# A change to a kernel

A Trainium2 kernel in raw Bass. Each change is traced through the code before it is run; then its result is given, and at the end why.

## The inputs

From the reference program:

~~~python
D_MODEL = 1024
BATCH = 1
SEQ = 512
DEPTH = 1
GRID_W = 64
MLA_HEADS = 8
MLA_NOPE = 64
MLA_ROPE = 32
MLA_V = 64
MLA_QK = MLA_NOPE + MLA_ROPE
Q_LORA = 256
KV_LORA = 128
MLA_WIDTH = MLA_HEADS * MLA_V
ROPE_THETA = 10000.0
Q_BLOCK = 128
NA_HEADS = 8
NA_DH = 64
NA_WIDTH = NA_HEADS * NA_DH
NA_KR_MAX = 8
NA_KC = 16
MIX_WIDTH = MLA_WIDTH + NA_WIDTH
OFF_CQ = 0
OFF_CKV = OFF_CQ + Q_LORA
OFF_KPE = OFF_CKV + KV_LORA
OFF_NA = OFF_KPE + MLA_ROPE
IN_COLS = OFF_NA + 3 * NA_WIDTH
N_GROUPS = 4
EXPERTS_PER_GROUP = 4
N_EXPERTS = N_GROUPS * EXPERTS_PER_GROUP
TOP_K_IN_GROUP = 2
D_EXPERT = 256
EPS = 1e-6
kernel_name = 'hybrid_mla_natten_hiermoe_encoder'
_drawn_inputs = setup_inputs
def setup_inputs(seed: int = 0) -> dict:
    key = jax.random.key(seed)
    ks = jax.random.split(key, 24)
    L, D = DEPTH, D_MODEL
    f32 = jnp.float32
    def nrm(k, shape, scale):
        return jax.random.normal(k, shape, f32) * scale
    def gain(k, shape):
        return 1.0 + 0.05 * jax.random.normal(k, shape, f32)
    return {
        'x': jax.random.normal(ks[0], (BATCH, SEQ, D), f32),
        'g_mix_norm': gain(ks[1], (L, D)),
        'w_in': nrm(ks[2], (L, D, IN_COLS), D ** -0.5),
        'g_q_a': gain(ks[3], (L, Q_LORA)),
        'w_q_b': nrm(ks[4], (L, Q_LORA, MLA_HEADS * MLA_QK), Q_LORA ** -0.5),
        'g_kv_a': gain(ks[5], (L, KV_LORA)),
        'w_kv_b': nrm(ks[6], (L, KV_LORA, MLA_HEADS * (MLA_NOPE + MLA_V)), KV_LORA ** -0.5),
        'g_mla_q': gain(ks[7], (L, MLA_QK)),
        'g_mla_k': gain(ks[8], (L, MLA_QK)),
        'g_na_q': gain(ks[9], (L, NA_DH)),
        'g_na_k': gain(ks[10], (L, NA_DH)),
        'na_rpb': nrm(ks[11], (L, NA_HEADS, 2 * NA_KR_MAX - 1, 2 * NA_KC - 1), 0.1),
        'g_mla_out': gain(ks[12], (L, MLA_WIDTH)),
        'g_na_out': gain(ks[13], (L, NA_WIDTH)),
        'w_out': nrm(ks[14], (L, MIX_WIDTH, D), MIX_WIDTH ** -0.5),
        'g_ffn_norm': gain(ks[15], (L, D)),
        'w_router_group': nrm(ks[16], (L, D, N_GROUPS), D ** -0.5),
        'b_router_group': nrm(ks[17], (L, N_GROUPS), 0.01),
        'w_router_expert': nrm(ks[18], (L, D, N_EXPERTS), D ** -0.5),
        'b_router_expert': nrm(ks[19], (L, N_EXPERTS), 0.01),
        'w_gate': nrm(ks[20], (L, N_EXPERTS, D, D_EXPERT), D ** -0.5),
        'w_up': nrm(ks[21], (L, N_EXPERTS, D, D_EXPERT), D ** -0.5),
        'w_down': nrm(ks[22], (L, N_EXPERTS, D_EXPERT, D), D_EXPERT ** -0.5),
    }
def setup_inputs(seed=0):
    import zlib
    import numpy as np
    out = dict(_drawn_inputs(seed))
    spreads = {}
    factors = {'b_router_group': 16.044, 'b_router_expert': 8.0}
    for name, (base, spread) in spreads.items():
        noise = np.random.default_rng([zlib.crc32(name.encode()), seed]).standard_normal(out[name].shape)
        drawn = base * np.exp(spread * noise) if base else spread * noise
        out[name] = __import__('jax').numpy.asarray(drawn.astype(out[name].dtype))
    for name, factor in factors.items():
        out[name] = (out[name] * factor).astype(out[name].dtype)
    return out
~~~

## The kernel

This version passes the check below. Parts that the changes do not touch are left out, as marked.

~~~python
import math
import numpy as np
import concourse.bass as bass
from concourse import mybir
from contextlib import ExitStack
P = 128
SEQ, D_MODEL = 512, 1024
T = SEQ // P
KD = D_MODEL // P
GRID_W = 64
ROWS = SEQ // GRID_W
TCOLS = GRID_W // T
ROPE_BASE = 10000.0
H = 8
NOPE, ROPE, DV = 64, 32, 64
QK = NOPE + ROPE
Q_LORA, KV_LORA = 256, 128
LAT = Q_LORA + KV_LORA + ROPE
DH = 64
NAW = H * DH
IN_COLS = LAT + 3 * NAW
# ... lines 22 to 33 left out
C_MIX, C_LAT, C_OUT, C_FFN = 0, 8, 11, 19
C_QG, C_KG, C_NQ, C_NK = 27, 28, 29, 30
NCOL = 31
# ... lines 37 to 53 left out
def build(nc, x, cols_d, rows_d, rope_d, rpb_d, consts_d, w_in_lat, w_in_k, w_in_q, w_in_v, w_qb, w_kvb, w_out, w_r,
# ... lines 55 to 61 left out
    with ctx:
# ... lines 63 to 65 left out
        arena = ctx.enter_context(nc.sbuf_tensor("arena", [P, 204 * KB], fp32))
# ... lines 67 to 79 left out
        kT = at(48, H, SEQ, parts=QK)
        qT = at(93, H, SEQ, parts=QK)
        w_q = at(32, KD, NAW)
        w_k = at(48, KD, NAW)
        w_v = at(64, KD, NAW)
        w_lat = at(80, KD, LAT)
        w_o = [at(32, 4, D_MODEL), at(64, 4, D_MODEL)]
        q_sb = at(124, T, H, QK)
        k_sb = at(80, T, H, QK)
        wqb_sb = at(93, 2, H * QK)
        wkvb_sb = at(99, H * (NOPE + DV))
        lat = at(103, T, LAT)
        latT = at(110, 3, SEQ)
# ... lines 93 to 95 left out
        naq = at(147, T, NAW)
        nak = at(155, T, NAW)
        nav = at(163, T, NAW)
# ... lines 99 to 143 left out
        cols = sm(NCOL)
# ... lines 145 to 172 left out
        bank = [ctx.enter_context(nc.psum_tensor(f"bank{i}", [P, 512], fp32)) for i in range(8)]
        TPB = [bank[0], bank[1]]
# ... lines 175 to 182 left out
        s_id, s_cols, s_rows, s_rope = sem("identity_in"), sem("cols_in"), sem("rows_in"), sem("rope_in")
        s_x = [sem(f"x_in{t}") for t in range(T)]
        s_win = [sem(f"w_in_in{g}") for g in range(4)]
        s_wlat = sem("w_lat_first_half_in")
# ... lines 187 to 189 left out
        s_sqx, s_tp = sem("x_squared"), sem("transposed")
        s_tpe = [sem("bank0_read_by_dve"), sem("bank1_read_by_dve")]
        s_tpa = [sem("bank0_read_by_act"), sem("bank1_read_by_act")]
        s_mm, s_mme = sem("projected"), sem("projection_read")
# ... lines 194 to 223 left out
        MU = T * H
        PAIRS = MU // 2
        SIDE_A = {9: ("nak", 0, 0), 10: ("nak", 2, 0), 11: ("naq", 0, 0), 13: ("naq", 2, 0)}
        SIDE_B = {4: ("ms", 0, 0), 8: ("ms", 0, 1), 9: ("nak", 1, 0), 10: ("nak", 3, 0), 11: ("naq", 1, 0),
# ... lines 228 to 231 left out
        order += [("lat", t, 0) for t in range(T)]
# ... lines 233 to 240 left out
        turn = {key: n for n, key in enumerate(order)}
        BY_ACT = ("k", "q", "nak", "naq")
        def bank_read(p):
            kind, t, h = order[p]
            if kind in ("nap", "p"):
                u = (MU if kind == "nap" else 0) + t * H + h
                return s_PT[u % 2], u // 2 + 1
            act = kind in BY_ACT
            same = [k[0] not in ("nap", "p") and (k[0] in BY_ACT) == act for k in order[p % 2:p + 1:2]]
            return (s_tpa if act else s_tpe)[p % 2], sum(same)
        roots = [("x", t) for t in range(T)] + [("lat", 0)] + [("qk", t) for t in range(T)] + [("nak", 0), ("naq", 0)]
        roots += [("oa", t) for t in range(T)] + [(w, t) for t in range(T) for w in ("ob", "x1")]
        root = {key: n for n, key in enumerate(roots)}
        dve_roots = [("lat", 0)] + [("qk", t) for t in range(T)] + [("nak", 0), ("naq", 0)]
        products = [("lat", t) for t in range(T)] + [("nak", 0), ("nak", 1)]
        products += [(w, t) for t in range(T) for w in ("q0", "q1", "kv0", "kv1")]
        products += [("nak", 2), ("nak", 3)] + [("naq", t) for t in range(T)] + [("nav", t) for t in range(T)]
        product = {key: n for n, key in enumerate(products)}
        NAV = product["nav", 0]
        def mme_after(i):
            return sum(2 if w in ("kv0", "kv1") else 1 for w, _ in products[:i + 1])
        def product_bank(i):
            return bank[2 + i % 4] if i < NAV else bank[6 + i % 2]
# ... lines 264 to 267 left out
        group = {key: n for n, key in enumerate(groups)}
# ... lines 269 to 307 left out
        def _(sp):
            sp.dma_start(x_sb[:, 0, :], x[0]).then_inc(s_x[0], 16)
            for half, ready in enumerate((s_wlat, s_win[0])):
# ... lines 311 to 314 left out
            sp.dma_start(w_k.rearrange("p k n -> p (k n)"), w_in_k).then_inc(s_win[1], 16)
            sp.dma_start(wqb_sb, w_qb.rearrange("(k p) n -> p k n", p=P)).then_inc(s_wqb, 16)
            sp.dma_start(wkvb_sb, w_kvb).then_inc(s_wkvb, 16)
            sp.dma_start(w_q.rearrange("p k n -> p (k n)"), w_in_q).then_inc(s_win[2], 16)
            sp.dma_start(w_v.rearrange("p k n -> p (k n)"), w_in_v).then_inc(s_win[3], 16)
# ... lines 320 to 343 left out
            sp.wait_ge(s_tp, turn["q", T - 1, 1] + 1)
# ... lines 345 to 348 left out
            sp.wait_ge(s_mm, NAV + T)
# ... lines 350 to 393 left out
        def _(pool):
# ... lines 395 to 413 left out
            def square(i, dst, src, evacs):
                pool.wait_ge(s_mme, evacs)
                if i >= 2:
                    pool.wait_ge(s_sqf, i - 1)
                nc.gpsimd.tensor_tensor(dst, src, src, ALU.mult).then_inc(s_sqr, 1)
            def flat(v):
                return v.rearrange("p a b -> p (a b)")
            def rotate_q(t):
                pool.wait_ge(s_qn, t + 1)
                rotate(nc.gpsimd, link, q_sb[:, t, :, NOPE:QK].rearrange("p h (a b c) -> p h a b c", a=2, b=2),
                       rope_cos[:, t], rope_sin[:, t], rope_tmp, H)
                pool.sem_inc(s_qr, 1)
            for t in range(T):
                square(t, sq[t % 2][:, 0:LAT], lat[:, t, :], mme_after(product["lat", t]))
            inverse_root(("lat", 0), flat(rs_lat), 3 * T)
            pool.wait_ge(s_rope, 32)
            for t in range(T):
                square(T + 2 * t, sq_qk[0], q_sb[:, t, :, :].rearrange("p h d -> p (h d)"), mme_after(product["q1", t]))
                square(T + 2 * t + 1, sq_qk[1][:, 0:512].rearrange("p (h d) -> p h d", h=H),
                       k_sb[:, t, :, 0:NOPE], mme_after(product["kv1", t]))
# ... lines 434 to 437 left out
            for w, (name, buf) in enumerate((("nak", nak), ("naq", naq))):
                for t in range(T):
                    square(3 * T + w * T + t, sq_qk[t % 2][:, 0:NAW], buf[:, t, :], mme_after(product[name, t]))
# ... lines 441 to 443 left out
            pool.wait_ge(s_tp, turn["q", T - 1, 1] + 1)
# ... lines 445 to 461 left out
            for w, (name, buf) in enumerate((("nak", nak), ("naq", naq))):
                pool.wait_ge(s_root, root[name, 0] + 1)
                for t in range(T):
                    v = buf[:, t, :].rearrange("p (h d) -> p h d", h=H)
                    nc.gpsimd.tensor_tensor(v, v, rs_na[:, w, t, :].unsqueeze(2).to_broadcast([P, H, DH]),
                                            ALU.mult).then_inc(s_nan, 1)
            def out_root(half, t):
                pool.wait_ge(*bank_read(turn["ms", half, t]))
# ... lines 470 to 525 left out
                    overflow(3)
                added(g, 1)
                added(g + 1, 0)
                add(g + 1, 1)
                add(g + 2, 0)
                added(g + 1, 1)
                added(g + 2, 0)
                add(g + 2, 1)
            added(LAST - 1, 1)
            add(LAST, 0)
            def extra_pool(g):
                added(g - 1, 0)
                add(g, 0)
                added(g, 0)
            passes(pool, extra_pool)
        @block.scalar
        def _(act):
            act.dma_start(cols, cols_d).then_inc(s_cols, 16)
            act.dma_start(rows, rows_d.to_broadcast([P, NROW])).then_inc(s_rows, 16)
            act.dma_start(rope_cos, rope_d[0]).then_inc(s_rope, 16)
            act.dma_start(rope_sin, rope_d[1]).then_inc(s_rope, 16)
            n = [0]
            def link(ins):
                n[0] += 1
                ins.then_inc(c_act, 1)
                act.wait_ge(c_act, n[0])
            for t in range(T):
                act.wait_ge(s_x[t], 16)
                nc.scalar.activation(xs[:, t, :], x_sb[:, t, :], ACT.Square, scale=D_MODEL ** -0.5,
                                     accum_out=ms_x[:, t:t + 1]).then_inc(s_sqx, 1)
            def projection(name, t, dst, width):
                i = product[name, t]
                act.wait_ge(s_root, root["x", t] + 1)
                act.wait_ge(s_mm, i + 1)
                nc.scalar.activation(dst[:, t, :], product_bank(i)[:, 0:width], ACT.Copy,
                                     scale=rs_x[:, t:t + 1]).then_inc(s_mme, 1)
            def queries_keys(t):
                i = product["q0", t]
                act.wait_ge(s_mm, i + 1)
                qf = q_sb[:, t, :, :].rearrange("p h d -> p (h d)")
                nc.scalar.copy(qf[:, 0:512], product_bank(i)[:, 0:512]).then_inc(s_mme, 1)
                act.wait_ge(s_mm, i + 2)
                nc.scalar.copy(qf[:, 512:768], product_bank(i + 1)[:, 0:256]).then_inc(s_mme, 1)
                for b in range(2):
                    act.wait_ge(s_mm, i + 3 + b)
                    src = product_bank(i + 2 + b)[:, :].rearrange("p (h c) -> p h c", h=4)
# ... lines 572 to 585 stand in the diff
                act.wait_ge(s_tp, p + 1)
                nc.scalar.activation(dst[:, :, t * P:(t + 1) * P],
                                     TPB[p % 2][:, :].rearrange("p (a b) -> p a b", a=4), ACT.Copy,
                                     scale=cols[:, col:col + 1]).then_inc(s_tpa[p % 2], 1)
            def scaled(u, probs):
                t, h = divmod(u % MU, H)
                act.wait_ge(s_rs, u + 1)
                nc.scalar.activation(probs, probs, ACT.Copy,
                                     scale=rsum[:, t % 2, u // MU, h:h + 1]).then_inc(s_ps, 1)
            def out_squares(half, t):
                act.wait_ge(s_oe, half * T + t + 1)
                act.wait_ge(s_osum, half * T + t)
                nc.scalar.activation(osq[half], OB[t % 2][:, :].rearrange("p (a b) -> p a b", a=4), ACT.Square,
                                     scale=NAW ** -0.5).then_inc(s_osq, 1)
            def last_squares(pair):
                for parity in range(2):
                    act.wait_ge(s_pv[parity], PAIRS + LAST_Q + pair + 1)
                act.wait_ge(s_osum, 2 * T - 1)
                nc.scalar.activation(osq[1][:, pair, :], OB[1][:, pair * P:(pair + 1) * P], ACT.Square,
                                     scale=NAW ** -0.5).then_inc(s_lsq, 1)
            def x1_squares(t):
                act.wait_ge(s_x1, group["b", t, 1] + 1)
                link(nc.scalar.activation(junk, x_sb[:, t, :], ACT.Square, scale=D_MODEL ** -0.5,
                                          accum_out=ms_x1[:, t:t + 1]))
                act.sem_inc(s_x1sq, 1)
            def h2_rows(t):
                act.wait_ge(s_root, root["x1", t] + 1)
                nc.scalar.activation(h2s[t][:, 0:D_MODEL], x_sb[:, t, :], ACT.Copy, scale=rs_x1[:, t:t + 1]).then_inc(s_h2s, 1)
            def top_exps(t):
                act.wait_ge(s_pick, t + 1)
                r = route[:, t, :]
                nc.scalar.activation(r[:, 68:72], r[:, 0:G], ACT.Exp, bias=r[:, 73:74],
                                     accum_out=r[:, 72:73])
                nc.scalar.activation(r[:, 74:75], r[:, 33:34], ACT.Exp, bias=r[:, 75:76]).then_inc(s_exps, 1)
            act.wait_ge(s_gc, 1)
            for t in range(T):
                projection("lat", t, lat, LAT)
            for t in range(2):
# ... lines 624 to 639 stand in the diff
                if u >= 2:
                    act.wait_ge(s_tp, turn[("p", *divmod(u - 2, H))] + 1)
                nc.scalar.activation(Pb[u % 2], SB[u % 2][:, :], ACT.Exp, bias=nmax[:, u % 2, h:h + 1],
                                     accum_out=ssum[:, t % 2, 0, h:h + 1]).then_inc(s_ex, 1)
            for e in range(PAIRS):
                s = e - 1
                if s % 4 == 0 and s > 0:
                    out_squares(0, s // 4 - 1)
                exps(2 * e)
                if s == 9:
                    act.wait_ge(s_bm, 1)
                if s in SIDE_A:
                    na_turned(*SIDE_A[s][:2])
                exps(2 * e + 1)
                for u in (2 * e, 2 * e + 1):
                    scaled(u, Pb[u % 2])
                if s in SIDE_B and SIDE_B[s][0] in BY_ACT:
                    na_turned(*SIDE_B[s][:2])
                if s % 4 == 0 and s > 0:
                    projection("nav", s // 4 - 1, nav, NAW)
            projection("nav", T - 1, nav, NAW)
            def na_exps(n_):
                t, h = divmod(n_, H)
                lo, hi = WIN[t]
                at0 = lo - P * max(t - 1, 0)
                act.wait_ge(s_mx, MU + n_ + 1)
                act.wait_ge(s_tp, turn[("nap", *divmod(n_ - 2, H)) if n_ >= 2 else ("p", T - 1, H - 2 + n_)] + 1)
                if n_ in (0, 1):
                    link(nc.scalar.memzero(Pb[n_][:, P:3 * P].rearrange("p (a b) -> p a b", a=2)[:, :, HALF:]))
                if n_ in (H, H + 1):
                    link(nc.scalar.memzero(Pb[n_ % 2][:, 0:HALF]))
                nc.scalar.activation(Pb[n_ % 2][:, at0:at0 + hi - lo], s_bias[n_ % 2][:, 0:hi - lo], ACT.Exp,
                                     bias=nmax[:, n_ % 2, h:h + 1], scale=-1.0,
                                     accum_out=ssum[:, t % 2, 1, h:h + 1]).then_inc(s_ex, 1)
            def na_scaled(n_):
                lo, hi = WIN[n_ // H]
                at0 = lo - P * max(n_ // H - 1, 0)
                scaled(MU + n_, Pb[n_ % 2][:, at0:at0 + hi - lo])
            for e in range(PAIRS):
                s = e - 1
                if s % 4 == 0:
                    out_squares(1 if s else 0, s // 4 - 1 if s else T - 1)
                if s > LAST_Q:
                    last_squares(s - LAST_Q - 1)
                for n_ in (2 * e, 2 * e + 1):
                    na_exps(n_)
# ... lines 686 to 714 left out
            def left_y(g):
# ... lines 716 to 719 left out
                nc.scalar.activation(y_sb[g % 3][:, 0:512], YR[g % 2][0][:, :], ACT.Copy,
                                     scale=tag_sb[:, g, 0:1]).then_inc(s_ya, 1)
            for g in range(LAST + 1):
                silu(g)
                if g + 4 <= LAST:
                    if g + 4 == LAST:
                        act.wait_ge(s_over, 16 * TOP * T)
                    load_x(g + 4)
                if g > 0:
                    left_y(g - 1)
            left_y(LAST)
            def extra_act(g):
                silu(g)
                left_y(g)
            passes(act, extra_act)
        @block.vector
        def _(dve):
            n = [0]
            def link(ins):
                n[0] += 1
                ins.then_inc(c_dve, 1)
                dve.wait_ge(c_dve, n[0])
            dve.wait_ge(s_cols, 16)
            link(nc.vector.tensor_scalar(cols[:, C_QG:C_QG + 1], cols[:, C_QG:C_QG + 1], QK ** -0.5, None, ALU.mult))
            nc.vector.tensor_scalar(cols[:, C_NQ:C_NQ + 1], cols[:, C_NQ:C_NQ + 1], DH ** -0.5, None,
                                    ALU.mult).then_inc(s_gc, 1)
            def with_gain(dst, key, blocks, col):
                p = turn[key]
                dve.wait_ge(s_tp, p + 1)
                nc.vector.tensor_tensor(dst, TPB[p % 2][:, 0:blocks * P].rearrange("p (a b) -> p a b", a=blocks),
                                        cols[:, col:col + blocks].unsqueeze(2).to_broadcast([P, blocks, P]),
                                        ALU.mult).then_inc(s_tpe[p % 2], 1)
            for t in range(T):
                for b in range(2):
                    with_gain(hT[:, 4 * b:4 * b + 4, t * P:(t + 1) * P], ("x", t, b), 4, C_MIX + 4 * b)
            dve.wait_ge(s_rows, 16)
            for t in range(T):
                dve.wait_ge(s_sqr, t + 1)
                for j, (a, b) in enumerate(((0, Q_LORA), (Q_LORA, Q_LORA + KV_LORA), (Q_LORA + KV_LORA, LAT))):
                    last = nc.vector.tensor_reduce(ms_lat[:, t, j:j + 1], sq[t % 2][:, a:b], AX.X, ALU.add)
                last.then_inc(s_sqf, 1)
            dve.wait_ge(s_sqf, T)
            link(nc.vector.tensor_tensor(rs_lat, ms_lat, rows[:, R_INVN:R_INVN + 3].unsqueeze(1).to_broadcast([P, T, 3]),
                                         ALU.mult))
            nc.vector.tensor_scalar(rs_lat, rs_lat, EPS, None, ALU.add).then_inc(s_var, 1)
            dve.wait_ge(s_root, root["lat", 0] + 1)
            for t in range(T):
# ... lines 767 to 780 stand in the diff
                nc.vector.tensor_reduce(ms_na[:, w, t, :], sq_qk[i % 2][:, 0:NAW].rearrange("p (h d) -> p h d", h=H),
                                        AX.X, ALU.add).then_inc(s_sqf, 1)
                if t == T - 1:
                    dve.wait_ge(s_sqf, i + 1)
                    nc.vector.tensor_scalar(rs_na[:, w], ms_na[:, w], 1.0 / DH, EPS, ALU.mult, ALU.add).then_inc(s_var, 1)
            def qk_means(t):
                iq, ik = T + 2 * t, T + 2 * t + 1
                dve.wait_ge(s_sqr, iq + 1)
                s3 = sq_qk[0][:, 0:H * QK].rearrange("p (h d) -> p h d", h=H)
                nc.vector.tensor_reduce(ms_qk[:, t, 0, :], s3[:, :, 0:NOPE], AX.X, ALU.add)
                nc.vector.tensor_reduce(ms_qk[:, t, 1, :], s3[:, :, NOPE:QK], AX.X, ALU.add).then_inc(s_sqf, 1)
                dve.wait_ge(s_sqr, ik + 1)
                nc.vector.tensor_reduce(ms_qk[:, t, 2, :], sq_qk[1][:, 0:512].rearrange("p (h d) -> p h d", h=H),
                                        AX.X, ALU.add).then_inc(s_sqf, 1)
                dve.wait_ge(s_sqf, ik + 1)
                link(nc.vector.tensor_tensor(rs_qk[:, t], ms_qk[:, t],
                                             rows[:, R_INVQ:R_INVQ + 3].unsqueeze(2).to_broadcast([P, 3, H]), ALU.mult))
                nc.vector.tensor_scalar(rs_qk[:, t], rs_qk[:, t], EPS, None, ALU.add).then_inc(s_var, 1)
            def qk_norm(t):
                dve.wait_ge(s_root, root["qk", t] + 1)
                pe_part = q_sb[:, t, :, NOPE:QK]
                link(nc.vector.tensor_tensor(pe_part, pe_part, rs_qk[:, t, 1, :].unsqueeze(2).to_broadcast([P, H, ROPE]),
                                             ALU.mult))
                link(nc.vector.tensor_tensor(q_sb[:, t, :, 0:NOPE], q_sb[:, t, :, 0:NOPE],
                                             rs_qk[:, t, 0, :].unsqueeze(2).to_broadcast([P, H, NOPE]), ALU.mult))
                nc.vector.tensor_tensor(pe_part, pe_part, rows[:, R_QPE:R_QPE + ROPE].unsqueeze(1).to_broadcast([P, H, ROPE]),
                                        ALU.mult).then_inc(s_qn, 1)
                nc.vector.tensor_copy(k_sb[:, t, :, NOPE:QK], kpr[:, t:t + 1, :].to_broadcast([P, H, ROPE]))
                nc.vector.tensor_tensor(k_sb[:, t, :, 0:NOPE], k_sb[:, t, :, 0:NOPE],
                                        rs_qk[:, t, 2, :].unsqueeze(2).to_broadcast([P, H, NOPE]), ALU.mult).then_inc(s_kn, 1)
            def probs_out(key, u, blocks):
                p = turn[key]
                dve.wait_ge(s_tp, p + 1)
                if u >= 2:
                    dve.wait_ge(s_pv[u % 2], u // 2)
                nc.vector.tensor_copy(PT[u % 2][:, 0:blocks, :],
                                      TPB[p % 2][:, 0:blocks * P].rearrange("p (a b) -> p a b", a=blocks))\
                    .then_inc(s_PT[u % 2], 1)
            def row_scale(u):
                t, h = divmod(u % MU, H)
                dve.wait_ge(s_ex, u + 1)
                nc.vector.reciprocal(rsum[:, t % 2, u // MU, h:h + 1],
                                     ssum[:, t % 2, u // MU, h:h + 1]).then_inc(s_rs, 1)
            def mix_out(half, t):
                for parity in range(2):
                    dve.wait_ge(s_pv[parity], (MU * half + (t + 1) * H) // 2)
                col = C_OUT + 4 * half
                nc.vector.tensor_tensor(mixTB if half else mixTA[t],
                                        OB[t % 2][:, :].rearrange("p (a b) -> p a b", a=4),
                                        cols[:, col:col + 4].unsqueeze(2).to_broadcast([P, 4, P]),
                                        ALU.mult).then_inc(s_oe, 1)
            def last_mix(pair):
                dve.wait_ge(s_lsq, pair + 1)
                col = C_OUT + 4 + pair
                nc.vector.tensor_scalar(mixTL[:, pair, :], OB[1][:, pair * P:(pair + 1) * P], cols[:, col:col + 1], None,
# ... lines 836 to 839 left out
            def side_turn(key):
                kind, t, b = key
                if kind == "ms":
                    p = turn[key]
                    dve.wait_ge(s_tp, p + 1)
                    nc.vector.tensor_copy(ms_o[:, t, b:b + 1], TPB[p % 2][:, 0:1]).then_inc(s_tpe[p % 2], 1)
                if kind == "h2":
                    with_gain(h2T[t % 2][:, 4 * b:4 * b + 4, :], key, 4, C_FFN + 4 * b)
# ... lines 848 to 882 left out
            def ranks_out(t):
# ... lines 884 to 889 left out
                for k in range(TOP):
                    link(nc.vector.tensor_tensor_reduce(out=route[:, t, 112:128], in0=chosen(t, k), in1=early, scale=1.0,
# ... lines 892 to 938 left out
            def biased(n):
# ... lines 940 to 944 left out
                nc.vector.tensor_tensor_reduce(out=s_bias[n % 2][:, 0:hi - lo], in0=SB[n % 2][:, 0:hi - lo],
                                               in1=bm[kind][:, h, :], scale=-1.0, scalar=3.0e38,
# ... lines 947 to 1026 left out
            def x_read(g):
                for b in range(2):
# ... lines 1029 to 1032 left out
                    nc.vector.tensor_tensor(xT[g % 2][:, 4 * b:4 * b + 4, :],
                                            (YR[1] if g == 1 else TPB)[b][:, :].rearrange("p (a b) -> p a b", a=4),
                                            cols[:, C_FFN + 4 * b:C_FFN + 4 * b + 4].unsqueeze(2)
# ... lines 1036 to 1074 left out
                if g + 2 <= LAST:
                    x_read(g + 2)
                    tile_tags(g + 2)
                hidden_read(g)
                if g == 0:
                    slots_out()
            right_y(LAST)
            def extra_dve(g):
                x_read(g)
                tile_tags(g)
                hidden(g)
                hidden_read(g)
                right_y(g)
            passes(dve, extra_dve)
        @block.tensor
        def _(pe):
            def transposes(key, blocks):
                p = turn[key]
                if p >= 2:
                    pe.wait_ge(*bank_read(p - 2))
                for b, s in enumerate(blocks):
                    last = nc.tensor.transpose(TPB[p % 2][0:s.shape[-1], b * P:(b + 1) * P], s, ident)
                last.then_inc(s_tp, 1)
            def four(buf, b):
                return [buf[:, (4 * b + j) * P:(4 * b + j + 1) * P] for j in range(4)]
            pe.wait_ge(s_id, 1)
            def x_transposes(t):
                pe.wait_ge(s_x[t], 16)
                for b in range(2):
                    transposes(("x", t, b), four(x_sb[:, t, :], b))
            def hT_ready(t):
                for b in range(2):
                    pe.wait_ge(*bank_read(turn["x", t, b]))
            def bank_free(i):
                if i >= NAV + 2:
                    pe.wait_ge(s_mme, mme_after(i - 2))
                elif 4 <= i < NAV:
                    pe.wait_ge(s_mme, mme_after(i - 4))
            def projection_chunk(name, t, k, w, width):
                i = product[name, t]
                last = nc.tensor.matmul(product_bank(i)[:, 0:width], hT[:, k, t * P:(t + 1) * P], w[:, k, :],
                                        start=(k == 0), stop=(k == KD - 1))
                if k == KD - 1:
                    last.then_inc(s_mm, 1)
            def projection(name, t, w, width, ready):
                pe.wait_ge(ready, 16)
# ... lines 1121 to 1136 stand in the diff
                pe.wait_ge(s_latn, t + 1)
                transposes(("lat", t, 0), [lat[:, t, k * P:(k + 1) * P] for k in range(3)])
            pe.wait_ge(s_wqb, 16)
            pe.wait_ge(s_wkvb, 16)
            for t in range(T):
                pe.wait_ge(*bank_read(turn["lat", t, 0]))
                i = product["q0", t]
                for lo, hi, w in ((0, 512, "q"), (512, H * QK, "q"), (0, 512, "kv"), (512, H * (NOPE + DV), "kv")):
                    bank_free(i)
                    for k in ((0, 1) if w == "q" else (2,)):
                        rhs = wqb_sb[:, k, lo:hi] if w == "q" else wkvb_sb[:, lo:hi]
                        last = nc.tensor.matmul(product_bank(i)[:, 0:hi - lo], latT[:, k, t * P:(t + 1) * P], rhs,
# ... lines 1149 to 1172 stand in the diff
                                 start=True, stop=True).then_inc(s_S, 1)
            def accumulator_free(q):
                if q >= 2:
                    pe.wait_ge(s_oe, q - 1)
                    pe.wait_ge(s_osq, q - 1)
            def value_pair(key, s, v, first, blocks):
                t, pair = divmod(s, H // 2)
                for j in range(2):
                    pe.wait_ge(s_PT[j], (0 if key == "p" else PAIRS) + s + 1)
                for b in range(blocks):
                    for j in range(2):
                        h = 2 * pair + j
                        last = nc.tensor.matmul(OB[t % 2][DV * j:DV * (j + 1), pair * P:(pair + 1) * P],
                                                v[:, first + b, h * DV:(h + 1) * DV], PT[j][:, b, :],
                                                start=(b == 0), stop=(b == blocks - 1))
                        if b == blocks - 1:
                            last.then_inc(s_pv[j], 1)
            def values(s):
# ... lines 1191 to 1196 stand in the diff
                    pe.wait_ge(s_ex, MU)
                else:
                    pe.wait_ge(s_mx, MU + 2 * s)
                for n in (2 * s, 2 * s + 1):
                    t, h = divmod(n, H)
                    lo, hi = WIN[t]
                    r = HALF * (h % 2)
                    nc.tensor.matmul(SB[n % 2][:, 0:hi - lo], naqT[r:r + DH, h // 2, t * P:(t + 1) * P],
                                     nakT[r:r + DH, h // 2, lo:hi], start=True, stop=True).then_inc(s_S, 1)
            def na_values(s):
                t, pair = divmod(s, H // 2)
                if pair == 0:
                    accumulator_free(T + t)
                    if t == T - 1:
                        pe.wait_ge(s_cnt, 1)
                    if t == T - 2:
                        pe.wait_ge(s_mme, mme_after(NAV + T - 1))
                if t == T - 1 and pair > 0:
                    pe.wait_ge(s_lm, pair)
                value_pair("nap", s, nav, max(t - 1, 0), 2 if t in (0, T - 1) else 3)
            def side_turn(key):
                kind, t, b = key
                if kind in ("nak", "naq"):
                    w = ("nak", "naq").index(kind)
                    pe.wait_ge(s_nan, w * T + t + 1)
                    transposes(key, four((nak, naq)[w][:, t, :], 0))
                if kind == "ms":
                    p = turn[key]
                    pe.wait_ge(*bank_read(p - 2))
                    pe.wait_ge(s_k, 16)
                    if t * T + b + 1 < 2 * T:
                        pe.wait_ge(s_osum, t * T + b + 1)
                        last = nc.tensor.matmul(TPB[p % 2][:, 0:1], osum, konst[:, K_ONE:K_ONE + 1], start=True, stop=True)
                    else:
                        for pair in range(4):
                            pe.wait_ge(s_lsq, pair + 1)
                            last = nc.tensor.matmul(TPB[p % 2][:, 0:1], osq[1][:, pair, :], konst[:, K_ONE:K_ONE + 1],
                                                    start=(pair == 0), stop=(pair == 3))
                    last.then_inc(s_tp, 1)
                if kind == "h2":
                    pe.wait_ge(s_x1, group["b", t, b] + 1)
                    transposes(key, four(x_sb[:, t, :], b))
            def out_projection(key, part):
                kind, t, b = key
                half = 1 if kind == "b" else 0
                g = group[key]
                if part == 0:
                    pe.wait_ge(s_wo[half], 16)
                    pe.wait_ge(s_oe, half * T + t + 1)
                    before = [i for i in range(g) if groups[i][2] == b]
                    if before:
                        pe.wait_ge(s_x1, before[-1] + 1)
                    else:
                        pe.wait_ge(s_mme, mme_after(NAV + T - 1))
                src = mixTB if half else mixTA[t]
                for k in (2 * part, 2 * part + 1):
                    last = nc.tensor.matmul(YB[b][:, :], src[:, k, :], w_o[half][:, k, b * 512:(b + 1) * 512],
                                            start=(k == 0), stop=(k == 3))
                if part == 1:
                    last.then_inc(s_y, 1)
            def last_projection(b, pair):
                pe.wait_ge(s_lm, pair + 1)
                if pair == 0:
                    pe.wait_ge(s_x1, group["b", T - 2, b] + 1)
                last = nc.tensor.matmul(YB[b][:, :], mixTL[:, pair, :], w_o[1][:, pair, b * 512:(b + 1) * 512],
                                        start=(pair == 0), stop=(pair == 3))
                if pair == 3:
                    last.then_inc(s_y, 1)
            def router(t, halves=(0, 1)):
                for b in halves:
                    pe.wait_ge(*bank_read(turn["h2", t, b]))
                    if b == 0 and t == 0:
                        pe.wait_ge(s_wr, 16)
                    if b == 0 and t < 2:
                        pe.wait_ge(s_oe, T + t + 2)
                        pe.wait_ge(s_osq, T + t + 2)
                    if b == 0 and t == 2:
                        pe.wait_ge(s_cnt, t)
                    for k in range(4 * b, 4 * b + 4):
                        last = nc.tensor.matmul(RB[t][:, 0:G + E], h2T[t % 2][:, k, :], w_r_sb[:, k, :],
                                                start=(k == 0), stop=(k == KD - 1))
                if b == 1:
                    last.then_inc(s_lg, 1)
            def ranks(t):
                pe.wait_ge(s_k, 16)
                pe.wait_ge(s_sel, t + 1)
                for i in range(t + 1):
# ... lines 1284 to 1294 stand in the diff
                    if u % KD == 0:
                        bank_free(NAV + u // KD)
                    projection_chunk("nav", u // KD, u % KD, w_v, NAW)
            def probs_turn(u):
                pe.wait_ge(s_ps, u + 1)
                transposes(("p", *divmod(u, H)), [Pb[u % 2][:, k * P:(k + 1) * P] for k in range(T)])
            scores(0)
            scores(1)
            for s in range(PAIRS):
                more = s + 1 < PAIRS
                if more:
                    scores(2 * s + 2)
                else:
                    nav_chunks(s)
                probs_turn(2 * s)
                if s in SIDE_A:
                    side_turn(SIDE_A[s])
                if more:
                    scores(2 * s + 3)
                probs_turn(2 * s + 1)
                if more:
                    nav_chunks(s)
                if s in SIDE_B:
                    side_turn(SIDE_B[s])
                if not more:
                    for t in range(T):
                        for name in ("nak", "naq"):
                            pe.wait_ge(*bank_read(turn[name, t, 0]))
                    na_pair(0)
                values(s)
            for s in range(MU // 2):
                if s + 1 < MU // 2:
                    na_pair(s + 1)
                if s in GROUP_AT:
                    out_projection(GROUP_AT[s], 0)
                if s > PAIRS - 3:
                    last_projection(s - PAIRS + 2, 0)
                for n in (2 * s, 2 * s + 1):
                    pe.wait_ge(s_ps, MU + n + 1)
                    blocks = 2 if n // H in (0, T - 1) else 3
                    transposes(("nap", *divmod(n, H)), [Pb[n % 2][:, b * P:(b + 1) * P] for b in range(blocks)])
                if s in GROUP_AT:
                    out_projection(GROUP_AT[s], 1)
                if s == PAIRS - 1:
                    router(2)
                if s > PAIRS - 3:
# ... lines 1341 to 1370 left out
            for p in (len(order) - 2, len(order) - 1):
                pe.wait_ge(*bank_read(p))
            def x_turns(g):
                into = YR[1] if g == 1 else TPB
# ... lines 1375 to 1382 left out
            def gate_up(g):
# ... lines 1384 to 1392 left out
                for k in range(KD):
                    for b, n in enumerate(loads_of(g)):
# ... lines 1395 to 1402 left out
            def down(g):
# ... lines 1404 to 1409 left out
                for half in range(2):
                    for k in range(2):
                        for b, n in enumerate(loads_of(g)):
# ... lines 1413 to 1433 left out
def kernel(**inputs):
# ... lines 1435 to 1443 left out
    cols = np.concatenate([
# ... lines 1445 to 1472 left out
    arrays = {
        "x": tiled(a["x"][0]), "cols": cols, "rows": rows, "rope": rope,
        "rpb": np.pad(a["na_rpb"].reshape(-1), RPB_PAD)[::-1], "consts": konst, "w_in_lat": by_part(0, LAT),
        "w_in_k": by_part(LAT + NAW, LAT + 2 * NAW), "w_in_q": by_part(LAT, LAT + NAW),
        "w_in_v": by_part(LAT + 2 * NAW, IN_COLS), "w_qb": a["w_q_b"][0],
# ... lines 1478 to 1491 left out
~~~

## The check

Each version is built for the chip and then run in the instruction-level simulator with its race detector on. The run must end, and the outputs must be finite and agree with the reference within bounds. A version can fail by a data race, a semaphore race, a deadlock, NaN or inf, wrong values, a read of memory that it has not written, or a refusal by the build. The simulator fills memory that was never written with NaN and refuses most reads of bytes that still belong to an earlier tile.

## Change 1, to the kernel above

~~~diff
--- before.py
+++ after.py
@@ -572,14 +572,14 @@
                     nc.scalar.copy(k_sb[:, t, 4 * b:4 * b + 4, 0:NOPE], src[:, :, 0:NOPE]).then_inc(s_mme, 1)
                     nc.scalar.copy(v_sb[:, t, :].rearrange("p (h c) -> p h c", h=H)[:, 4 * b:4 * b + 4, :],
                                    src[:, :, NOPE:]).then_inc(s_mme, 1)
-            def qk_turned(t):
-                for w, (dst, col) in enumerate(((kT, C_KG), (qT, C_QG))):
-                    for b in range(2):
-                        p = turn[("k", "q")[w], t, b]
-                        act.wait_ge(s_tp, p + 1)
-                        nc.scalar.activation(dst[:, 4 * b:4 * b + 4, t * P:(t + 1) * P],
-                                             TPB[p % 2][0:QK, :].rearrange("p (a b) -> p a b", a=4), ACT.Copy,
-                                             scale=cols[0:QK, col:col + 1]).then_inc(s_tpa[p % 2], 1)
+            def turned(name, t):
+                dst, col = (kT, C_KG) if name == "k" else (qT, C_QG)
+                for b in range(2):
+                    p = turn[name, t, b]
+                    act.wait_ge(s_tp, p + 1)
+                    nc.scalar.activation(dst[:, 4 * b:4 * b + 4, t * P:(t + 1) * P],
+                                         TPB[p % 2][0:QK, :].rearrange("p (a b) -> p a b", a=4), ACT.Copy,
+                                         scale=cols[0:QK, col:col + 1]).then_inc(s_tpa[p % 2], 1)
             def na_turned(name, t):
                 dst, col = (nakT, C_NK) if name == "nak" else (naqT, C_NQ)
                 p = turn[name, t, 0]
@@ -624,16 +624,20 @@
                 projection("nak", t, nak, NAW)
             for t in range(T):
                 queries_keys(t)
-            for t in range(2, T):
-                projection("nak", t, nak, NAW)
-            qk_turned(0)
+            projection("nak", 2, nak, NAW)
+            turned("k", 0)
+            projection("nak", 3, nak, NAW)
+            turned("q", 0)
             projection("naq", 0, naq, NAW)
-            qk_turned(1)
+            turned("k", 1)
+            turned("q", 1)
             projection("naq", 1, naq, NAW)
+            turned("k", 2)
             projection("naq", 2, naq, NAW)
-            qk_turned(2)
+            turned("q", 2)
+            turned("k", 3)
             projection("naq", 3, naq, NAW)
-            qk_turned(3)
+            turned("q", 3)
             def exps(u):
                 t, h = divmod(u, H)
                 act.wait_ge(s_mx, u + 1)
@@ -767,14 +771,15 @@
                 nc.vector.tensor_scalar(lat[:, t, 0:Q_LORA], lat[:, t, 0:Q_LORA], rs_lat[:, t, 0:1], None, ALU.mult)
                 nc.vector.tensor_scalar(lat[:, t, Q_LORA:Q_LORA + KV_LORA], lat[:, t, Q_LORA:Q_LORA + KV_LORA],
                                         rs_lat[:, t, 1:2], None, ALU.mult).then_inc(s_latn, 1)
+            for t in range(T):
+                with_gain(latT[:, :, t * P:(t + 1) * P], ("lat", t, 0), 3, C_LAT)
+            dve.wait_ge(s_rope, 32)
+            for t in range(T):
                 link(nc.vector.scalar_tensor_tensor(kpr[:, t, :], lat[:, t, Q_LORA + KV_LORA:LAT], rs_lat[:, t, 2:3],
                                                     rows[:, R_KPE:R_KPE + ROPE], ALU.mult, ALU.mult))
-            dve.wait_ge(s_rope, 32)
             for t in range(T):
                 rotate(nc.vector, link, kpr[:, t:t + 1, :].rearrange("p h (a b c) -> p h a b c", a=2, b=2),
                        rope_cos[:, t], rope_sin[:, t], kpe_tmp, 1)
-            for t in range(T):
-                with_gain(latT[:, :, t * P:(t + 1) * P], ("lat", t, 0), 3, C_LAT)
             def na_means(w, t):
                 i = 3 * T + w * T + t
                 dve.wait_ge(s_sqr, i + 1)
@@ -1121,16 +1126,21 @@
                 bank_free(product[name, t])
                 for k in range(KD):
                     projection_chunk(name, t, k, w, width)
-            x_transposes(0)
-            pe.wait_ge(s_wlat, 16)
-            for t in range(T):
+            def latents(t):
                 hT_ready(t)
                 for k in range(KD):
                     if k == KD // 2:
                         pe.wait_ge(s_win[0], 16)
                     projection_chunk("lat", t, k, w_lat, LAT)
-                if t + 1 < T:
-                    x_transposes(t + 1)
+            x_transposes(0)
+            pe.wait_ge(s_wlat, 16)
+            latents(0)
+            x_transposes(1)
+            x_transposes(2)
+            latents(1)
+            x_transposes(3)
+            latents(2)
+            latents(3)
             for t in range(2):
                 projection("nak", t, w_k, NAW, s_win[1])
             for t in range(T):
@@ -1149,24 +1159,33 @@
                                                 start=(k != 1), stop=(k != 0))
                     last.then_inc(s_mm, 1)
                     i += 1
-            def qk_turns(t):
+            def key_turns(t):
                 pe.wait_ge(s_kn, t + 1)
+                for b in range(2):
+                    transposes(("k", t, b), [k_sb[:, t, 4 * b + j, :] for j in range(4)])
+            def query_turns(t):
                 pe.wait_ge(s_qr, t + 1)
-                for name, buf in (("k", k_sb), ("q", q_sb)):
-                    for b in range(2):
-                        transposes((name, t, b), [buf[:, t, 4 * b + j, :] for j in range(4)])
-            for t in range(2, T):
-                projection("nak", t, w_k, NAW, s_win[1])
-            qk_turns(0)
+                for b in range(2):
+                    transposes(("q", t, b), [q_sb[:, t, 4 * b + j, :] for j in range(4)])
+            projection("nak", 2, w_k, NAW, s_win[1])
+            key_turns(0)
+            projection("nak", 3, w_k, NAW, s_win[1])
+            query_turns(0)
             projection("naq", 0, w_q, NAW, s_win[2])
-            qk_turns(1)
+            key_turns(1)
+            query_turns(1)
             projection("naq", 1, w_q, NAW, s_win[2])
+            key_turns(2)
             projection("naq", 2, w_q, NAW, s_win[2])
-            qk_turns(2)
+            query_turns(2)
+            key_turns(3)
             projection("naq", 3, w_q, NAW, s_win[2])
-            qk_turns(3)
+            query_turns(3)
             def scores(u):
                 t, h = divmod(u, H)
+                if h == 0:
+                    for b in range(2):
+                        pe.wait_ge(*bank_read(turn["q", t, b]))
                 if u >= 2:
                     pe.wait_ge(s_ex, u - 1)
                 nc.tensor.matmul(SB[u % 2][:, :], qT[:, h, t * P:(t + 1) * P], kT[:, h, :],
@@ -1191,6 +1210,8 @@
                 t, pair = divmod(s, H // 2)
                 if pair == 0:
                     accumulator_free(t)
+                if s == 0:
+                    pe.wait_ge(s_mme, mme_after(NAV - 1))
                 value_pair("p", s, v_sb, 0, T)
             def na_pair(s):
                 if s == 0:
@@ -1284,11 +1305,10 @@
                     last = nc.tensor.matmul(KB_OF[t][:, 32:32 + E], konst[:, K_ONE:K_ONE + P] if i < t else konst[:, K_TRI:K_TRI + P],
                                             sels[:, i, 0:E], start=(i == 0), stop=(i == t))
                 last.then_inc(s_rank, 1)
-            pe.wait_ge(s_mme, mme_after(NAV - 1))
-            for t in range(T):
-                for name in ("k", "q"):
-                    for b in range(2):
-                        pe.wait_ge(*bank_read(turn[name, t, b]))
+            pe.wait_ge(s_mme, mme_after(NAV - 3))
+            for t in range(T):
+                for b in range(2):
+                    pe.wait_ge(*bank_read(turn["k", t, b]))
             pe.wait_ge(s_win[3], 16)
             def nav_chunks(s):
                 for u in (2 * s, 2 * s + 1):
~~~

### Trace

1. The diff, hunk by hunk.
- ACT `qk_turned(t)` becomes `turned(name, t)`. It copies `TPB[p % 2]` into `kT` or `qT` and increments `s_tpa[p % 2]`.
- ACT schedule: nak2, k0, nak3, q0, naq0, k1, q1, naq1, k2, naq2, q2, k3, naq3, q3.
- DVE: the `latT` `with_gain` loop moves ahead of the `s_rope` wait, the `kpr` products and the rotation.
- PE: `latents(t)` is new, and `x_transposes` calls are regrouped.
- PE: `qk_turns` splits into `key_turns` (waits `s_kn`) and `query_turns` (waits `s_qr`). Projections are interleaved, and `scores` waits for `q` reads at `h == 0`.
- PE: `values(0)` gains a wait on `mme_after(NAV - 1)`.
- PE: the wait before the scores drops to `mme_after(NAV - 3)` plus the `k` reads.

2. Do the transposes still follow `turn`? Before, each t ran k b0, k b1, q b0, q b1. Now `key_turns(t)` then `query_turns(t)` give the same sequence for t = 0 to 3. The x turns still run 0, 1, 2, 3 before the lat turns. The `order` lines for these kinds are left out, but the relative sequence is unchanged, so `bank_read(p - 2)` keeps its meaning.

3. Do the ACT and PE sequences pair without a cycle? The PE runs nak2, k0, nak3, q0, naq0, k1, q1, naq1, k2, naq2, q2, k3, naq3, q3. ACT runs the same list. Each ACT item waits only for the PE item of its own place, while the PE waits for earlier items. For `q0` b0, `bank_read(p - 2)` is the read of `k0` b0, already in ACT's past. No cycle appears here.

4. Product numbers: lat 0 to 3, nak0 and nak1 4 and 5, the q/kv products 6 to 21, nak2 22, nak3 23, naq 24 to 27, so `NAV` is 28. For nak3, `bank_free(23)` waits `mme_after(19)`, which covers products up to 19. That is an ACT read in `queries_keys(3)`, before `projection("nak", 2, ...)` and before `turned("k", 0)`.

5. DVE move. `with_gain` for lat waits `s_tp` and reads `TPB`. The PE lat transposes wait `s_latn`, raised in the earlier loop over t that scales `lat`. With that loop whole, four increments come before the first `with_gain`. The PE needs `bank_read` of older x turns, which DVE did earlier. The path is free of a cycle. `kpr` now reads `lat[:, t, 384:416]` later.

6. Does anything overwrite `lat` before that later read? `qT = at(93, H, SEQ)` takes 8 * 512 * 4 = 16 KiB, so 93 to 109. `lat = at(103, T, LAT)` takes 6.5 KiB, so 103 to 109.5. They overlap. The first `qT` write follows `query_turns(0)`, which waits `s_qr` 1, which follows `s_qn` 1 from `qk_norm(0)`, later on DVE than the linked `kpr` products. `link` waits for completion. This one is closed. `wqb_sb` (93 to 99) and `wkvb_sb` (99 to 103) are last read by products 6 to 21, ahead of `query_turns(0)` on the PE; the Trainium skill's TensorE page says matmuls complete in program order, so the `s_tp` count covers them.

7. Same question for `kT`. `kT = at(48, H, SEQ, parts=QK)` is 16 KiB on partitions 0 to 95: 48 to 64. `w_k = at(48, KD, NAW)` is 8 * 512 * 4 = 16 KiB: also 48 to 64, on 128 partitions. The two are the same bytes. Who still reads `w_k` when `kT` is first written?
- Before the change, `for t in range(2, T): projection("nak", t, w_k, ...)` came ahead of `qk_turns(0)`. The `s_tp` value that let ACT write `kT` therefore stood after every `w_k` matmul.
- Now the PE issues `projection("nak", 2, ...)`, `key_turns(0)`, then `projection("nak", 3, w_k, NAW, s_win[1])`.

8. Run it. The PE finishes `("k", 0, 0)` on bank p % 2 and raises `s_tp` to p + 1. ACT, past its nak2 read, passes `act.wait_ge(s_tp, p + 1)` and writes `kT[:, 0:4, 0:128]`. In `w_k` terms that is `w_k[0:96, k, 0:128]` for k = 0 to 3. The `b = 1` turn writes k = 4 to 7, same columns. Meanwhile the PE goes through `pe.wait_ge(ready, 16)`, met long ago, and `bank_free(23)`, met before ACT reached nak2. It then reads `w_k[:, k, :]` as the moving operand for k = 0 to 7.

9. Does any wait order the two? ACT's next wait for nak3, `s_mm` 24, stands after both `turned("k", 0)` writes. On the PE no `bank_read(turn["k", 0, b])` stands before nak3; it first comes in `query_turns(0)`, afterwards. Neither direction has an edge: the write is not held for the reads, and the reads are not held for the write. The engines are independent processors that only semaphores order. The suspicion is not closed. If ACT wins, nak rows for t = 3 use turned keys as weights; those values would also be wrong.

10. Other aliases. `w_q` is 32 to 48 and clear of `kT` (48 to 64) and `qT` (93 to 109), so the naq interleaving is harmless on that count. `k_sb` (80 to 92) lies over `w_lat` (80 to 93), but its first writer waits for a kv product, after all lat products.

11. `key_turns(t)` without `s_qr`: `k_sb` is finished by DVE before `s_kn`, the nope half and the copied `kpr` both. The increment is on the last DVE instruction, and the in-order queue covers the copy ahead of it; the same pair fed the earlier version through `s_kn` as well, and the dropped `s_qr` concerned `q_sb`, which keys do not read.

12. Reduced score wait: `mme_after(25)` frees banks 2 and 3, and `values(0)` waits for product 27, freeing banks 4 and 5. The definitions of `SB` and `OB` are left out, so this stays undecided. `scores(0)` waits for all `k` and the `q` of t = 0; later t are guarded at `h == 0`.

13. Weighing. The `kT` write against the nak3 reads of `w_k` has no ordering edge on any schedule, and it comes before the scores. The detector should meet it ahead of any comparison of outputs. The forecast is a data race in SBUF at 48 to 64 KiB.

Verdict before the run: it fails with a data race (chance of passing: 4 in 100).

### Result

The version failed with a data race.

~~~text
RaceCondition: Single-core race (core 0)
WRITE(arena) without proper synchronization with prior op READ(arena) which is PE instruction #133, but this WRITE is only synchronized with PE instructions through #128.
Prior Instruction I-3698 :  PE Matmult wait:S[projection_read]>=26 out=[dt.float32@bank5_set:[[512, 128], [1, 512]]] in=[dt.float32@arena_set+12288:[[52224, 128], [1, 512]], dt.float32@arena_set+4480:[[52224, 128], [1, 128]]] start_tensor_calc=True stop_tensor_calc=False tile_size=(128, 128) tile_position=(0, 0) 
Current Instruction I-1177 : ACT Activation wait:S[transposed]>=13 out=[dt.float32@arena_set+12288:[[52224, 96], [512, 4], [1, 128]]] in=[dt.float32@bank0_set:[[512, 96], [1, 512]], 0, dt.float32@small_set+28:[[980, 96], [1, 1]], 0] func=ActivationFunctionType.Copy  update:S[bank0_read_by_act]++1
~~~

## Trying a fix

Steps 7 to 9 found it. The prior READ, PE #133 into `bank5`, is nak3's k = 0 matmul on `w_k`; the WRITE, waiting `transposed` >= 13, is the `kT` copy for `("k", 0, 0)`, covered only through #128. Issuing nak3 ahead of `key_turns(0)` restores the edge.

~~~diff
--- before.py
+++ after.py
@@ -1169,6 +1169,6 @@
                     transposes(("q", t, b), [q_sb[:, t, 4 * b + j, :] for j in range(4)])
             projection("nak", 2, w_k, NAW, s_win[1])
+            projection("nak", 3, w_k, NAW, s_win[1])
             key_turns(0)
-            projection("nak", 3, w_k, NAW, s_win[1])
             query_turns(0)
             projection("naq", 0, w_q, NAW, s_win[2])
~~~

Every `w_k` matmul now precedes the transposes whose `s_tp` count admits the first `kT` write. ACT keeps its order: `("k", 0)` needs nothing after nak3 on the PE, and `bank_free(23)` asks only for reads in `queries_keys`, so no cycle arises. Product numbers and counts stay. The remaining risk is a hidden fault in the reduced score wait, since the definitions of `SB` and `OB` are left out; banks 2 and 3 for `SB` are likely. Chance of passing: 90 in 100.

The patched version passed the check.

The pass confirms that the race is cured. One PE slot is given up, `key_turns(0)` between nak2 and nak3; the rest of the change stays. Not run on a chip.

"needs nothing after nak3 on the PE" is false: `turned("k", 0)` waits for `key_turns(0)`, now after nak3. "asks only for reads in `queries_keys`" is false: `mme_after(19)` also counts six lat and nak reads. The finding of no cycle holds, since nak3 waits for no ACT read after those of `queries_keys(3)`. Banks for `SB` were guessed.

## Why change 1 failed

The rule comes from the code and the result: a write over aliased bytes that another engine reads needs a wait, direct or through other semaphores, implying that those reads have finished. Before the change, both late nak projections stood ahead of `qk_turns(0)` on the PE, so the `s_tp` value that released the first `kT` write also covered the last `w_k` matmul.

A chip could be harmed too: engines are ordered only by semaphores, and a matmul could take turned keys as weights.

The trace in hindsight. The forecast of a data race was right, and steps 7 to 9 decided it.

Step 3 is false in "Each ACT item waits only for the PE item of its own place": `projection` also has `act.wait_ge(s_root, root["x", t] + 1)`, already passed for every t in the lat projections. Its finding of no cycle holds.

Step 5 names only reads of x turns that DVE did earlier. The lat transposes of t = 2 and 3 wait for the DVE reads of the lat turns 0 and 1, which the moved loop itself makes. Its finding of no cycle holds too, since those reads come first in that loop.

Step 12 rested on left-out `SB` and `OB` definitions. The patched version keeps those reduced waits, the moved `kpr` reads and the split turns, so its pass settles these doubts for this check, not for a chip.

To carry over. When work is reordered on an engine, check which buffers share bytes, and whether the first write over an older buffer still waits for that buffer's last read. Here the write is the ACT copy out of PSUM into `kT`; the count it waits for, or an earlier wait on ACT, has to stand after the last `w_k` matmul.
